# A change to a kernel

A Trainium2 kernel in Tile for eight cores. Each change is traced through the code before it is run; then its result is given, and at the end why.

## The inputs

From the reference program:

~~~python
D_MODEL = 1024
BATCH = 1
SEQ = 256
DEPTH = 1
CHUNK = 64
EPS = 1e-6
GLA_HEADS = 4
GLA_DK = 64
GLA_DV = 128
GLA_GATE_RANK = 16
GLA_GATE_TAU = 16.0
GLA_GATE_BIAS_INIT = 2.0
ATT_HEADS = 8
ATT_DH = 64
N_BACK_CHUNKS = 8
BAND_CHUNKS = N_BACK_CHUNKS + 1
REL_CLIP = 256
MASK_VALUE = -1e30
N_EXPERTS = 32
TOP_K = 4
D_FF = D_MODEL
SWIGLU_ALPHA = 1.702
SWIGLU_LIMIT = 7.0
MOE_BLOCK = 256
GLA_QK_W = GLA_HEADS * GLA_DK
GLA_V_W = GLA_HEADS * GLA_DV
ATT_W = ATT_HEADS * ATT_DH
MIX_W = GLA_V_W + ATT_W
IN_SIZES = (GLA_QK_W, GLA_QK_W, GLA_V_W, GLA_GATE_RANK, GLA_V_W, ATT_W, ATT_W, ATT_W)
IN_W = sum(IN_SIZES)
IN_SPLITS = [int(s) for s in np.cumsum(IN_SIZES)[:-1]]
kernel_name = "hybrid_gla_bandattn_moe_block"
_drawn_inputs = setup_float32
def setup_float32(seed: int = 0) -> dict:
    key = jax.random.key(0)
    ks = jax.random.split(key, 17)
    f32 = jnp.float32
    L, D = DEPTH, D_MODEL
    nrm = lambda k, shape, s: jax.random.normal(k, shape, f32) * s
    return {
        "x": nrm(ks[0], (BATCH, SEQ, D), 1.0),
        "norm1_g": 1.0 + nrm(ks[1], (L, D), 0.02),
        "w_in": nrm(ks[2], (L, D, IN_W), D ** -0.5),
        "gla_gate_up": nrm(ks[3], (L, GLA_GATE_RANK, GLA_QK_W), GLA_GATE_RANK ** -0.5),
        "gla_gate_bias": GLA_GATE_BIAS_INIT + nrm(ks[4], (L, GLA_QK_W), 0.1),
        "gla_norm_g": 1.0 + nrm(ks[5], (L, GLA_DV), 0.02),
        "q_norm_g": 1.0 + nrm(ks[6], (L, ATT_DH), 0.02),
        "k_norm_g": 1.0 + nrm(ks[7], (L, ATT_DH), 0.02),
        "rel_bias": nrm(ks[8], (L, ATT_HEADS, 2 * REL_CLIP + 1), 0.3),
        "w_out": nrm(ks[9], (L, MIX_W, D), MIX_W ** -0.5),
        "norm2_g": 1.0 + nrm(ks[10], (L, D), 0.02),
        "router_w": nrm(ks[11], (L, D, N_EXPERTS), D ** -0.5),
        "router_b": nrm(ks[12], (L, N_EXPERTS), 0.01),
        "moe_w_in": nrm(ks[13], (L, N_EXPERTS, D, 2 * D_FF), D ** -0.5),
        "moe_b_in": nrm(ks[14], (L, N_EXPERTS, 2 * D_FF), 0.01),
        "moe_w_out": nrm(ks[15], (L, N_EXPERTS, D_FF, D), D_FF ** -0.5),
        "moe_b_out": nrm(ks[16], (L, N_EXPERTS, D), 0.01),
    }
def setup_float32(seed=0):
    import zlib
    import numpy as np
    out = dict(_drawn_inputs(seed))
    spreads = {}
    factors = {'q_norm_g': 3.012,
     'k_norm_g': 8.0,
     'moe_b_in': 8.0,
     'moe_b_out': 8.0,
     'gla_norm_g': 2.912,
     'router_b': 2.815}
    for name, (base, spread) in spreads.items():
        noise = np.random.default_rng([zlib.crc32(name.encode()), seed]).standard_normal(out[name].shape)
        drawn = base * np.exp(spread * noise) if base else spread * noise
        out[name] = __import__('jax').numpy.asarray(drawn.astype(out[name].dtype))
    for name, factor in factors.items():
        out[name] = (out[name] * factor).astype(out[name].dtype)
    return out
def setup_inputs():
    return {k: jnp.asarray(v).astype(jnp.bfloat16) for k, v in setup_float32(0).items()}
~~~

## The kernel

This version passes the check below.

~~~python
import contextlib
from concourse import mybir
import concourse.bass as bass
CORES = ("core_a", "core_b", "hbm")
BF = mybir.dt.bfloat16
FP = mybir.dt.float16
F32 = mybir.dt.float32
ACT = mybir.ActivationFunctionType
ALU = mybir.AluOpType
AX = mybir.AxisListType
GROUPS = [list(range(8))]
EPS = 1e-6
NE = 4
CAP = 64
RING = 15
WARM = 12
AHEAD = 3
def input_shard_spec():
    return {
        "rel_bias": (None, CORES, None),
        "moe_w_in": (None, CORES, None, None),
        "moe_w_out": (None, CORES, None, None),
        "moe_b_in": (None, CORES, None),
        "moe_b_out": (None, CORES, None),
    }
def kernel(tc, ins, outs):
    nc = tc.nc
    V, S, G, T = nc.vector, nc.scalar, nc.gpsimd, nc.tensor
    out = outs[0]
    x = ins["x"][0]
    w_in = ins["w_in"][0]
    w_out = ins["w_out"][0]
    with contextlib.ExitStack() as es, tc.sbuf_pool(name="sb", bufs=1) as sb, tc.sbuf_pool(name="wr", bufs=RING) as wr, \
            tc.psum_pool(name="pp", bufs=8) as pp:
        def st(shape, dt, name, tag=None):
            return sb.tile(shape, dt, name=name, tag=tag or name)
        def ps(shape=(128, 512), dt=F32, name="ps"):
            return pp.tile(list(shape), dt, name=name, tag="ps")
        MA = st([128, 8, 256], FP, "MA")
        XA = st([128, 8, 256], FP, "XA")
        rf = st([128, 8, 256], FP, "rf")
        OA = st([128, 8, 256], FP, "OA")
        PIECES = [(0, 256), (512, 128), (768, 128)]
        Yp = [st([128, 8, n], FP, f"Y{col}") for col, n in PIECES]
        bufs = [MA, XA, rf, OA] + Yp
        cc = es.enter_context(tc.collective(replica_groups=GROUPS, shared_outs=[b[:] for b in bufs], sems=len(bufs)))
        recv = {id(b): s for b, s in zip(bufs, cc.sems)}
        def exchange(dst, src, **pattern):
            sem = recv[id(dst)]
            inc = cc.remote_dma_broadcast_einops(dst[:], src, remote_sem=sem, **pattern)
            cc.wait_inc(sem, inc, acquire=[dst[:]])
        def allgather(dst, src):
            exchange(dst, src, repeat="R p f -> S p R f")
        gr = st([16, 128], BF, "gr")
        S.dma_start(out=gr[0:8, :], in_=ins["norm1_g"][0].rearrange("(k p) -> k p", p=128))
        S.dma_start(out=gr[8:16, :], in_=ins["norm2_g"][0].rearrange("(k p) -> k p", p=128))
        xn = st([128, 2, 1024], BF, "xn", "A")
        for t in range(2):
            S.dma_start(out=xn[:, t, :], in_=x[128 * t:128 * t + 128, :])
        pid = nc.sync.partition_id()
        pidg = nc.gpsimd.partition_id()
        half = pid // 2
        par = pid % 2
        W = st([128, 8, 528], BF, "W", "W")
        wv = w_in.rearrange("(k p) n -> p k n", p=128)
        LR, QK, CC, OGQ = 0, 16, 144, 400
        cols = [(0, 1024 + 0 * pid, 16),
                (16, pid * 64 + 1552, 64),
                (80, pid * 64 + 2064, 64),
                (144, half * 64 + 256, 64),
                (208, pid * 64 + 512, 64),
                (272, pid * 64 + 576 - par * 128, 64),
                (336, pid * 64 + 2576, 64),
                (400, pid * 64 + 1040, 64),
                (464, half * 64, 64)]
        for d, off, n in cols:
            nc.sync.dma_start(out=W[:, :, d:d + n], in_=wv[:, :, bass.ds(off, n)])
        wo = st([128, 8, 128], BF, "wo")
        wov = w_out.rearrange("(h r p) n -> h p r n", h=2, p=64)
        for h in range(2):
            nc.sync.dma_start(out=wo[64 * h:64 * h + 64, :, :], in_=wov[h][:, :, bass.ds(pid * 128, 128)])
        xsl = st([128, 2, 128], BF, "xsl")
        pv = nc.vector.partition_id()
        V.tensor_copy(xsl[:], xn[:, :, bass.ds(pv * 128, 128)])
        ht = st([128, 2, 128], BF, "ht")
        gqk = st([128, 1], BF, "gqk")
        gn = st([64, 1], BF, "gn")
        up = st([32, 64], BF, "up")
        rw = st([128, 8, 32], BF, "rw")
        rbb = st([128, 32], BF, "rbb")
        bi = st([128, 128], BF, "bi")
        bo = st([128, 256], BF, "bo")
        rel = ins["rel_bias"][0, 0]
        halfg = pidg // 2
        wi_d = ins["moe_w_in"][0].rearrange("e (k p) n -> e p k n", p=128)
        wo_d = ins["moe_w_out"][0].rearrange("e (k p) n -> e p k n", p=128)
        chunks = {}
        last = []
        def pace(inst):
            if len(last) >= AHEAD:
                tc.add_manual_dep(inst.ins, last[-AHEAD].ins.name,
                                  mybir.DependencyInfo(mybir.DependencyClass.Sync, mybir.DependencyReason.DATA),
                                  reason="bounded weight prefetch")
            last.append(inst)
        def load_in(e, c):
            w = wr.tile([128, 8, 512], BF, name="w", tag="w")
            for h in range(2):
                pace(nc.sync.dma_start(out=w[:, :, 256 * h:256 * h + 256],
                                       in_=wi_d[e][:, :, 1024 * h + 256 * c:1024 * h + 256 * c + 256]))
            chunks[("i", e, c)] = w
        def load_out(e, h):
            w = wr.tile([128, 8, 512], BF, name="w", tag="w")
            if (e, h) == (NE - 1, 1):
                for q in range(2):
                    for kh in range(q + 1):
                        ks = slice(4 * kh, 4 * kh + 4 if q else 8)
                        pace(nc.sync.dma_start(out=w[:, ks, 256 * q:256 * q + 256],
                                               in_=wo_d[e][:, ks, 512 + 256 * q:768 + 256 * q]))
            else:
                for q in range(2):
                    pace(nc.sync.dma_start(out=w[:, 4 * q:4 * q + 4, :], in_=wo_d[e][:, 4 * q:4 * q + 4, 512 * h:512 * h + 512]))
            chunks[("o", e, h)] = w
        order = []
        for e in range(NE):
            order += [(load_in, e, c) for c in range(4)] + [(load_out, e, h) for h in range(2)]
        for f, e, c in order[:RING]:
            f(e, c)
        def sel(dst, src, pattern, base, cm, op, fill):
            G.affine_select(out=dst, in_=src, compare_op=op, fill=fill, base=base, pattern=pattern, channel_multiplier=cm)
        nc.scalar.preload_act_table_set("natural_log_exp_and_others")
        idf = st([128, 128], F32, "idf")
        G.memset(idf[:], 0.0)
        sel(idf[:], idf[:], [[-1, 128]], 0, 1, ALU.not_equal, 1.0)
        idb = st([128, 128], BF, "idb")
        V.tensor_copy(idb[:], idf[:])
        idh = st([128, 128], FP, "idh")
        V.tensor_copy(idh[:], idf[:])
        jx = st([128, 128], BF, "jx")
        G.memset(jx[:], 0.0)
        sel(jx[:], jx[:], [[1, 128]], -127, 1, ALU.not_equal, 1.0)
        um = st([128, 128], F32, "um")
        G.memset(um[:], 1.0)
        sel(um[:], um[:], [[-1, 128]], 0, 1, ALU.is_gt, 0.0)
        V.memset(um[64:128, 0:64], 0.0)
        ind = st([128, 2], F32, "ind")
        V.memset(ind[:], 0.0)
        V.memset(ind[0:64, 0:1], 1.0)
        V.memset(ind[64:128, 1:2], 1.0)
        bd = st([128, 128], BF, "bd")
        V.memset(bd[:], 0.0)
        V.memset(bd[0:64, 0:64], 1.0 / 64)
        V.memset(bd[64:128, 64:128], 1.0 / 64)
        m128 = st([128, 64], BF, "m128")
        V.memset(m128[:], 1.0 / 128)
        mcol = st([128, 1], BF, "mcol")
        V.memset(mcol[:], 1.0 / 1024)
        tri = st([128, 128], BF, "tri")
        G.memset(tri[:], 1.0)
        sel(tri[:], tri[:], [[1, 128]], 0, -1, ALU.is_gt, 0.0)
        ones = st([128, 128], BF, "ones")
        V.memset(ones[:], 1.0)
        mrow = st([128, 128], BF, "mrow")
        V.memset(mrow[:], 0.0)
        V.memset(mrow[0:1, 0:64], 1.0)
        mneg = st([128, 64], BF, "mneg")
        V.memset(mneg[:], -1e30)
        io = st([128, CAP], F32, "io")
        G.iota(io[:], pattern=[[1, CAP]], base=0, channel_multiplier=0, allow_small_or_imprecise_dtypes=True)
        with nc.allow_non_contiguous_dma(reason="small per-partition parameters"):
            G.dma_start(out=up[0:16, :], in_=ins["gla_gate_up"][0][:, bass.ds(halfg * 64, 64)])
            G.dma_start(out=up[16:17, :], in_=ins["gla_gate_bias"][0][bass.ds(halfg * 64, 64)].rearrange("(o f) -> o f", o=1))
            G.dma_start(out=gqk[0:64, :], in_=ins["q_norm_g"][0].rearrange("(p o) -> p o", o=1))
            G.dma_start(out=gqk[64:128, :], in_=ins["k_norm_g"][0].rearrange("(p o) -> p o", o=1))
            G.dma_start(out=gn[:], in_=ins["gla_norm_g"][0][bass.ds((pidg % 2) * 64, 64)].rearrange("(p o) -> p o", o=1))
            src = rel[129:129 + 128]
            G.dma_start(out=ht[:].rearrange("p a b -> p (a b)"), in_=bass.AP(tensor=src.tensor, offset=src.offset, ap=[[1, 128], [1, 256]]))
            G.dma_start(out=rw[:], in_=ins["router_w"][0].rearrange("(k p) e -> p k e", p=128))
            rsrc = ins["router_b"][0]
            G.dma_start(out=rbb[:], in_=bass.AP(tensor=rsrc.tensor, offset=rsrc.offset, ap=[[0, 128], [1, 32]]))
        G.memset(bi[:], 0.0)
        G.memset(bo[:], 0.0)
        G.dma_start(out=bi[0:16 * NE, :], in_=ins["moe_b_in"][0].rearrange("e (m f) -> (e m) f", f=128))
        G.dma_start(out=bo[0:4 * NE, :], in_=ins["moe_b_out"][0].rearrange("e (b f) -> (e b) f", f=256))
        eps = st([128, 1], F32, "eps")
        V.memset(eps[:], EPS)
        def rsqrt(dst, src, scale=1.0):
            S.activation(dst, src, ACT.Ln, bias=eps[0:dst.shape[0], :], scale=scale)
            S.activation(dst, dst, ACT.Exp, scale=-0.5)
        p = ps((128, 16), BF)
        T.transpose(p[:], gr[:], idb[0:16, 0:16])
        g12 = st([128, 16], F32, "g12")
        V.tensor_copy(g12[:], p[:])
        g1, g2f = g12[:, 0:8], g12[:, 8:16]
        junk = st([128, 1024], BF, "junk", "E")
        ss = st([128, 2], F32, "ss")
        rr = st([128, 2], F32, "rr")
        xs = st([128, 2, 1024], FP, "xs", "B")
        xT = st([128, 8, 256], FP, "xT", "C")
        for t in range(2):
            S.activation(junk[:], xn[:, t, :], ACT.Square, accum_out=ss[:, t:t + 1])
            rsqrt(rr[:, t:t + 1], ss[:, t:t + 1], 1.0 / 1024)
            V.tensor_scalar(out=xs[:, t, :], in0=xn[:, t, :], scalar1=rr[:, t:t + 1], scalar2=None, op0=ALU.mult)
            for hk in range(2):
                p = ps((128, 4, 128), FP)
                for k in range(4):
                    T.transpose(p[:, k, :], xs[:, t, (4 * hk + k) * 128:(4 * hk + k + 1) * 128], idh[:])
                V.tensor_tensor(out=xT[:, 4 * hk:4 * hk + 4, 128 * t:128 * t + 128], in0=p[:],
                                in1=g1[:, 4 * hk:4 * hk + 4].unsqueeze(2).to_broadcast([128, 4, 128]), op=ALU.mult)
        pw = ps()
        for i in range(WARM):
            T.matmul(pw[:], idh[:], xs[:, 0, 0:512], start=True, stop=True)
        def projT(c0, m):
            p = ps((m, 256))
            for k in range(8):
                T.matmul(p[:], W[:, k, c0:c0 + m], xT[:, k, :], start=(k == 0), stop=(k == 7))
            return p
        lrT = st([32, 256], FP, "lrT")
        V.memset(lrT[:], 1.0)
        p = projT(LR, 16)
        V.tensor_copy(lrT[0:16, :], p[:])
        pqk = projT(QK, 128)
        pz = ps((128, 2, 64))
        for t in range(2):
            T.matmul(pz[:, t, :], lrT[0:17, 128 * t:128 * t + 128], up[0:17, :], start=True, stop=True)
        z = st([128, 2, 64], F32, "z")
        na = st([128, 2, 64], F32, "na")
        V.tensor_copy(z[:], pz[:])
        V.scalar_tensor_tensor(out=na[:], in0=z[:], scalar=-1.0, in1=z[:], op0=ALU.mult, op1=ALU.min)
        S.activation(na[:], na[:], ACT.Exp)
        S.activation(na[:], na[:], ACT.Ln, bias=1.0)
        V.scalar_tensor_tensor(out=z[:], in0=z[:], scalar=0.0, in1=na[:], op0=ALU.min, op1=ALU.subtract)
        gqf = st([128, 1], F32, "gqf")
        V.tensor_scalar(out=gqf[0:64, :], in0=gqk[0:64, :], scalar1=0.125, scalar2=None, op0=ALU.mult)
        V.tensor_copy(gqf[64:128, :], gqk[64:128, :])
        sqb = st([128, 256], BF, "sqb")
        S.activation(sqb[:], pqk[:], ACT.Square)
        pms = ps((128, 256))
        T.matmul(pms[:], bd[:], sqb[:], start=True, stop=True)
        rq = st([128, 256], F32, "rq")
        rsqrt(rq[:], pms[:])
        qT = st([64, 256], FP, "qT")
        kT = st([64, 256], FP, "kT")
        V.scalar_tensor_tensor(out=qT[:], in0=pqk[0:64, :], scalar=gqf[0:64, :], in1=rq[0:64, :], op0=ALU.mult, op1=ALU.mult)
        V.scalar_tensor_tensor(out=kT[:], in0=pqk[64:128, :], scalar=gqf[64:128, :], in1=rq[64:128, :], op0=ALU.mult, op1=ALU.mult)
        pc_ = ps((128, 2, 256))
        for t in range(2):
            for k in range(8):
                T.matmul(pc_[:, t, :], xT[:, k, 128 * t:128 * t + 128], W[:, k, CC:CC + 256], start=(k == 0), stop=(k == 7))
        vv = st([128, 2, 192], FP, "vv")
        S.copy(vv[:], pc_[:, :, 64:256])
        pc = ps((128, 2, 64))
        pt = ps((64, 4))
        for t in range(2):
            T.matmul(pc[:, t, :], um[:], z[:, t, :], start=True, stop=True)
            T.matmul(pt[:, 2 * t:2 * t + 2], z[:, t, :], ind[:], start=True, stop=True)
        ed = st([128, 2, 64], F32, "ed")
        S.activation(ed[:], pc[:], ACT.Exp, scale=1.0 / 16)
        dec = st([64, 4], F32, "dec")
        S.activation(dec[:], pt[:], ACT.Exp, scale=1.0 / 16)
        kd = st([128, 2, 2, 64], FP, "kd")
        V.memset(kd[:], 0.0)
        for c in range(2):
            r = slice(64 * c, 64 * c + 64)
            V.tensor_tensor(out=kd[r, :, c, :], in0=pc_[r, :, 0:64], in1=ed[r, :, :], op=ALU.mult)
        pr = [None, None]
        sm = st([128, 2], F32, "sm")
        nm = st([128, 2], F32, "nm")
        for t in range(2):
            p = ps((128, 256))
            w = 128 * (t + 1)
            for kt in range(t + 1):
                T.matmul(p[:, 128 * kt:128 * kt + 128], ht[:, t - kt, :], jx[:], start=(kt == 0), stop=False)
            T.matmul(p[:, w - 64:w], mrow[:], mneg[:], start=False, stop=False)
            T.matmul(p[:, 0:w], qT[:, 128 * t:128 * t + 128], kT[:, 0:w], start=False, stop=True)
            V.tensor_reduce(out=nm[:, t:t + 1], in_=p[:, 0:w], axis=AX.X, op=ALU.max, negate=True)
            pe = st([128, w], FP, f"pe{t}")
            S.activation(pe[:], p[:, 0:w], ACT.Exp, bias=nm[:, t:t + 1], accum_out=sm[:, t:t + 1])
            pr[t] = pe
        pogq = projT(OGQ, 128)
        gqT = st([64, 256], F32, "gqT")
        S.activation(gqT[:], pogq[64:128, :], ACT.Copy, scale=0.125)
        gnf = st([64, 1], F32, "gnf")
        V.tensor_copy(gnf[:], gn[:])
        sg = st([64, 256], F32, "sg")
        V.tensor_scalar(out=sg[:], in0=pogq[0:64, :], scalar1=-1.0, scalar2=40.0, op0=ALU.mult, op1=ALU.min)
        S.activation(sg[:], sg[:], ACT.Exp)
        S.activation(sg[:], sg[:], ACT.Ln, bias=1.0)
        S.activation(sg[:], sg[:], ACT.Exp, scale=-1.0)
        V.scalar_tensor_tensor(out=sg[:], in0=pogq[0:64, :], scalar=gnf[:], in1=sg[:], op0=ALU.mult, op1=ALU.mult)
        pu = ps((64, 4, 128))
        for t in range(2):
            for c in range(2):
                T.matmul(pu[:, 2 * t + c, :], kd[:, t, c, :], vv[:, t, 0:128], start=True, stop=True)
        sf = st([64, 4, 128], F32, "sf")
        V.tensor_copy(sf[:, 0, :], pu[:, 0, :])
        for n in range(1, 4):
            V.scalar_tensor_tensor(out=sf[:, n, :], in0=sf[:, n - 1, :], scalar=dec[:, n:n + 1], in1=pu[:, n, :],
                                   op0=ALU.mult, op1=ALU.add)
        po = ps((128, 256))
        for n in range(4):
            T.matmul(po[:, 64 * n:64 * n + 64], sf[:, n, :], gqT[:, 64 * n:64 * n + 64], start=True, stop=True)
        V.reciprocal(sm[:], sm[:])
        p = ps((128, 3, 128), FP)
        for t in range(2):
            V.tensor_scalar(out=pr[t][:], in0=pr[t][:], scalar1=sm[:, t:t + 1], scalar2=None, op0=ALU.mult)
            for kt in range(t + 1):
                T.transpose(p[:, t + kt, :], pr[t][:, 128 * kt:128 * kt + 128], idh[:])
        pT = st([128, 3, 128], FP, "pT")
        V.tensor_copy(pT[:], p[:])
        mixT = st([128, 256], FP, "mixT")
        p = ps((128, 256))
        T.matmul(p[64:128, 0:128], vv[:, 0, 128:192], pT[:, 0, :], start=True, stop=True)
        T.matmul(p[64:128, 128:256], vv[:, 0, 128:192], pT[:, 1, :], start=True, stop=False)
        T.matmul(p[64:128, 128:256], vv[:, 1, 128:192], pT[:, 2, :], start=False, stop=True)
        S.copy(mixT[64:128, :], p[64:128, :])
        sqo = st([128, 256], BF, "sqo")
        S.activation(sqo[:], po[:], ACT.Square)
        pss = ps((64, 256))
        T.matmul(pss[:], m128[:], sqo[:], start=True, stop=True)
        t1 = st([64, 256], F32, "t1")
        V.tensor_tensor(out=t1[:], in0=po[0:64, :], in1=sg[:], op=ALU.mult)
        rg = st([64, 256], F32, "rg")
        rsqrt(rg[:], pss[:])
        V.tensor_tensor(out=mixT[0:64, :], in0=t1[:], in1=rg[:], op=ALU.mult)
        allgather(MA, mixT[:])
        px = ps((128, 256))
        for t in range(2):
            T.matmul(px[:, 128 * t:128 * t + 128], xsl[:, t, :], idb[:], start=(t == 0), stop=False)
        for r in range(8):
            T.matmul(px[:], wo[:, r, :], MA[:, r, :], start=False, stop=(r == 7))
        x1h = st([128, 256], FP, "x1h")
        V.tensor_copy(x1h[:], px[:])
        x1f = st([128, 256], F32, "x1f")
        S.copy(x1f[:], px[:])
        allgather(XA, x1h[:])
        x1n = st([128, 2, 128], F32, "x1n")
        p = ps((128, 2, 128))
        for t in range(2):
            T.transpose(p[:, t, :], x1f[:, 128 * t:128 * t + 128], idf[:])
        V.tensor_copy(x1n[:], p[:])
        grw = st([128, 8, 32], FP, "grw")
        V.tensor_tensor(out=grw[:], in0=rw[:], in1=g2f[:].unsqueeze(2).to_broadcast([128, 8, 32]), op=ALU.mult)
        sqx = st([128, 8, 256], BF, "sqx", "E")
        S.activation(sqx[:, 0:4, :], XA[:, 0:4, :], ACT.Square)
        V.tensor_tensor(out=sqx[:, 4:8, :], in0=XA[:, 4:8, :], in1=XA[:, 4:8, :], op=ALU.mult)
        plg = ps((128, 2, 32))
        psq = ps((128, 2))
        for t in range(2):
            for k in range(8):
                T.matmul(plg[:, t, :], XA[:, k, 128 * t:128 * t + 128], grw[:, k, :], start=(k == 0), stop=(k == 7))
        for t in range(2):
            for k in range(8):
                T.matmul(psq[:, t:t + 1], sqx[:, k, 128 * t:128 * t + 128], mcol[:], start=(k == 0), stop=(k == 7))
        r2 = st([128, 2], F32, "r2")
        rsqrt(r2[:], psq[:])
        lg = st([128, 2, 32], F32, "lg")
        m8 = st([128, 2, 8], F32, "m8")
        mk = st([128, 2, 32], BF, "mk")
        nm0 = st([128, 2], F32, "nm0")
        gt = st([128, 2, 32], F32, "gt")
        for t in range(2):
            V.scalar_tensor_tensor(out=lg[:, t, :], in0=plg[:, t, :], scalar=r2[:, t:t + 1], in1=rbb[:], op0=ALU.mult, op1=ALU.add)
            V.max(out=m8[:, t, :], in_=lg[:, t, :])
            V.tensor_scalar(out=mk[:, t, :], in0=lg[:, t, :], scalar1=m8[:, t, 3:4], scalar2=None, op0=ALU.is_ge)
        V.tensor_scalar(out=nm0[:], in0=m8[:, :, 0], scalar1=-1.0, scalar2=None, op0=ALU.mult)
        pp_ = ps((128, 2, 32))
        T.matmul(pp_[:, 0, :], tri[:], mk[:, 0, :], start=True, stop=True)
        T.matmul(pp_[:, 1, :], ones[:], mk[:, 0, :], start=True, stop=False)
        T.matmul(pp_[:, 1, :], tri[:], mk[:, 1, :], start=False, stop=True)
        pos = st([128, 2, 32], F32, "pos")
        V.tensor_scalar(out=pos[:], in0=mk[:], scalar1=-1024.0, scalar2=1024.0, op0=ALU.mult, op1=ALU.add)
        V.tensor_tensor(out=pos[:], in0=pos[:], in1=pp_[:], op=ALU.add)
        NS = NE * CAP
        pos4 = st([128, 2, NE], F32, "pos4")
        V.tensor_copy(pos4[:], pos[:, :, bass.ds(pv * NE, NE)])
        se = st([128, 2, NE, CAP], FP, "se")
        for t in range(2):
            V.tensor_tensor(out=se[:, t], in0=io[:].unsqueeze(1).to_broadcast([128, NE, CAP]),
                            in1=pos4[:, t, :].unsqueeze(2).to_broadcast([128, NE, CAP]), op=ALU.is_equal)
        H = st([128, 2, 1024], FP, "H", "B")
        for t in range(2):
            p = ps((128, 8, 128), FP)
            for k in range(8):
                T.transpose(p[:, k, :], XA[:, k, 128 * t:128 * t + 128], idh[:])
            S.activation(H[:, t, :], p[:].rearrange("p k f -> p (k f)"), ACT.Copy, scale=r2[:, t:t + 1])
        hg = st([128, 8, NS], FP, "hg", "C")
        for pq in range(2):
            for kq in range(2):
                p = ps((128, 4, 128))
                for k in range(4):
                    for t in range(2):
                        T.matmul(p[:, k, :], H[:, t, 128 * (4 * kq + k):128 * (4 * kq + k) + 128],
                                 se[:, t, 2 * pq:2 * pq + 2, :].rearrange("p e s -> p (e s)"), start=(t == 0), stop=(t == 1))
                V.tensor_tensor(out=hg[:, 4 * kq:4 * kq + 4, 128 * pq:128 * pq + 128], in0=p[:],
                                in1=g2f[:, 4 * kq:4 * kq + 4].unsqueeze(2).to_broadcast([128, 4, 128]), op=ALU.mult)
        for t in range(2):
            S.activation(gt[:, t, :], lg[:, t, :], ACT.Exp, bias=nm0[:, t:t + 1])
        V.tensor_tensor(out=gt[:], in0=gt[:], in1=mk[:], op=ALU.mult)
        gsum = st([128, 2], F32, "gsum")
        V.tensor_reduce(out=gsum[:], in_=gt[:], axis=AX.X, op=ALU.add)
        V.reciprocal(gsum[:], gsum[:])
        V.tensor_tensor(out=gt[:], in0=gt[:], in1=gsum[:].unsqueeze(2).to_broadcast([128, 2, 32]), op=ALU.mult)
        gt4 = st([128, 2, NE], F32, "gt4")
        V.tensor_copy(gt4[:], gt[:, :, bass.ds(pv * NE, NE)])
        pcn = ps((128, 32))
        for t in range(2):
            T.matmul(pcn[:], ones[:], mk[:, t, :], start=(t == 0), stop=(t == 1))
        cmx = st([128, 1], F32, "cmx")
        V.tensor_reduce(out=cmx[:], in_=pcn[:], axis=AX.X, op=ALU.max)
        cmi = st([128, 1], mybir.dt.int32, "cmi")
        V.tensor_copy(cmi[:], cmx[:])
        pfx = st([128, 2, 1024], FP, "pfx", "A")
        G.memset(pfx[:], 0.0)
        XS = 256 - CAP
        fullest = nc.values_load(cmi[0:1, 0:1], min_val=0, max_val=256)
        with tc.If(fullest > CAP):
            iox = st([128, XS], F32, "iox", "vv")
            hx = MA[:].rearrange("p r f -> p (r f)")[:, 0:8 * XS].rearrange("p (k f) -> p k f", k=8)
            sx = MA[:].rearrange("p r f -> p (r f)")[:, 8 * XS:10 * XS].rearrange("p (t f) -> p t f", t=2)
            ax = XA[:].rearrange("p r f -> p (r f)")[:, 0:8 * XS].rearrange("p (k f) -> p k f", k=8)
            G.iota(iox[:], pattern=[[1, XS]], base=CAP, channel_multiplier=0, allow_small_or_imprecise_dtypes=True)
            for e in range(NE):
                for t in range(2):
                    V.tensor_scalar(out=sx[:, t, :], in0=iox[:], scalar1=pos4[:, t, e:e + 1], scalar2=None, op0=ALU.is_equal)
                for k in range(8):
                    p = ps((128, XS))
                    for t in range(2):
                        T.matmul(p[:], H[:, t, 128 * k:128 * k + 128], sx[:, t, :], start=(t == 0), stop=(t == 1))
                    V.tensor_scalar(out=hx[:, k, :], in0=p[:], scalar1=g2f[:, k:k + 1], scalar2=None, op0=ALU.mult)
                for t in range(2):
                    V.tensor_scalar(out=sx[:, t, :], in0=sx[:, t, :], scalar1=gt4[:, t, e:e + 1], scalar2=None, op0=ALU.mult)
                sxT = st([64, 3, 2, 128], FP, "sxT", "sgt")
                for b in range(3):
                    p = ps((64, 2, 128), FP)
                    for t in range(2):
                        T.transpose(p[:, t, :], sx[:, t, 64 * b:64 * b + 64], idh[:])
                    V.tensor_copy(sxT[:, b, :, :], p[:])
                for c in range(4):
                    wx = st([128, 8, 512], BF, "wx", "W")
                    for h in range(2):
                        G.dma_start(out=wx[:, :, 256 * h:256 * h + 256], in_=wi_d[e][:, :, 1024 * h + 256 * c:1024 * h + 256 * c + 256])
                    for m in range(2):
                        pq = []
                        for h in range(2):
                            p = ps((128, XS))
                            row = 16 * e + 8 * h + 2 * c + m
                            T.matmul(p[:], bi[:], idb[:, row:row + 1].to_broadcast([128, XS]), start=True, stop=False)
                            for k in range(8):
                                T.matmul(p[:], wx[:, k, 256 * h + 128 * m:256 * h + 128 * m + 128], hx[:, k, :], start=False, stop=(k == 7))
                            pq.append(p)
                        gs2 = st([128, 2, XS], F32, "gs2", "sg3")
                        gx, sx_ = gs2[:, 0, :], gs2[:, 1, :]
                        lx = st([128, XS], F32, "lx", "rq")
                        V.tensor_scalar(out=gx, in0=pq[0][:], scalar1=7.0, scalar2=None, op0=ALU.min)
                        S.activation(sx_, gx, ACT.Sigmoid, scale=1.702)
                        V.tensor_scalar(out=lx[:], in0=pq[1][:], scalar1=7.0, scalar2=-7.0, op0=ALU.min, op1=ALU.max)
                        V.scalar_tensor_tensor(out=lx[:], in0=lx[:], scalar=1.0, in1=gx, op0=ALU.add, op1=ALU.mult)
                        V.tensor_tensor(out=ax[:, 2 * c + m, :], in0=lx[:], in1=sx_, op=ALU.mult)
                for h in range(2):
                    wx = st([128, 8, 512], BF, "wx", "W")
                    G.dma_start(out=wx[:], in_=wo_d[e][:, :, 512 * h:512 * h + 512])
                    yx = st([64, 3, 512], FP, "yx", "E")
                    for b in range(3):
                        p = ps((64, 512))
                        for q in range(2):
                            row = 4 * e + 2 * h + q
                            T.matmul(p[:, 256 * q:256 * q + 256], idb[:, row:row + 1].to_broadcast([128, 64]), bo[:], start=(q == 0), stop=False)
                        for k in range(8):
                            T.matmul(p[:], ax[:, k, 64 * b:64 * b + 64], wx[:, k, :], start=False, stop=(k == 7))
                        S.copy(yx[:, b, :], p[:])
                    for t in range(2):
                        p = ps((128, 512))
                        for b in range(3):
                            T.matmul(p[:], sxT[:, b, t, :], yx[:, b, :], start=(b == 0), stop=(b == 2))
                        d = pfx[:, t, 512 * h:512 * h + 512]
                        V.tensor_tensor(out=d, in0=d, in1=p[:], op=ALU.add)
        sgt = st([128, 2, NE - 1, 2, CAP], FP, "sgt")
        for t in range(2):
            for dup in range(2):
                V.tensor_tensor(out=sgt[:, t, :, dup, :], in0=se[:, t, 0:NE - 1, :],
                                in1=gt4[:, t, 0:NE - 1].unsqueeze(2).to_broadcast([128, NE - 1, CAP]), op=ALU.mult)
        sT = st([128, NE - 1, 2, 128], FP, "sT")
        p = ps((128, NE - 1, 2, 128), FP)
        for e in range(NE - 1):
            for t in range(2):
                T.transpose(p[:, e, t, :], sgt[:, t, e, :, :].rearrange("p d s -> p (d s)"), idh[:])
        V.tensor_copy(sT[:], p[:])
        W2 = st([128, 4096], FP, "W2", "W")
        sT3 = W2[:, 0:2048].rearrange("p (r t f) -> p r t f", r=8, t=2)
        for t in range(2):
            sg3 = sb.tile([128, 8, 2, CAP], FP, name="sg3", tag="sg3")
            V.tensor_tensor(out=sg3[:, :, 0, :], in0=io[:].unsqueeze(1).to_broadcast([128, 8, CAP]),
                            in1=pos[:, t, NE - 1::NE].unsqueeze(2).to_broadcast([128, 8, CAP]), op=ALU.is_equal)
            V.tensor_tensor(out=sg3[:, :, 0, :], in0=sg3[:, :, 0, :],
                            in1=gt[:, t, NE - 1::NE].unsqueeze(2).to_broadcast([128, 8, CAP]), op=ALU.mult)
            G.tensor_copy(sg3[:, :, 1, :], sg3[:, :, 0, :])
            p = ps((128, 8, 128), FP)
            for r in range(8):
                T.transpose(p[:, r, :], sg3[:, r, :, :].rearrange("p d s -> p (d s)"), idh[:])
            V.tensor_copy(sT3[:, :, t, :], p[:])
        for f, e, c in order[RING:]:
            f(e, c)
        y = W2[:, 2048:2048 + 512 * (NE - 1)].rearrange("p (e h f) -> p e h f", e=NE - 1, h=2)
        pf = st([128, 2048], FP, "pf", "E")
        def expert_in(e):
            act = sb.tile([128, 8, CAP], FP, name="act", tag="act", bufs=2)
            for c in range(4):
                w = chunks[("i", e, c)]
                p = ps((128, 4, CAP))
                for m in range(4):
                    row = 16 * e + (8 if m >= 2 else 0) + 2 * c + m % 2
                    T.matmul(p[:, m, :], bi[:], idb[:, row:row + 1].to_broadcast([128, CAP]), start=True, stop=False)
                    for k in range(8):
                        T.matmul(p[:, m, :], w[:, k, 128 * m:128 * m + 128], hg[:, k, CAP * e:CAP * e + CAP], start=False, stop=(k == 7))
                gl = sb.tile([128, 2, CAP], F32, name="gl", tag="gl", bufs=2)
                sg_ = sb.tile([128, 2, CAP], F32, name="sg_", tag="sg_", bufs=2)
                ln = sb.tile([128, 2, CAP], F32, name="ln", tag="ln", bufs=2)
                V.tensor_scalar(out=gl[:], in0=p[:, 0:2, :], scalar1=7.0, scalar2=None, op0=ALU.min)
                S.activation(sg_[:], gl[:], ACT.Sigmoid, scale=1.702)
                V.tensor_scalar(out=ln[:], in0=p[:, 2:4, :], scalar1=7.0, scalar2=-7.0, op0=ALU.min, op1=ALU.max)
                V.scalar_tensor_tensor(out=ln[:], in0=ln[:], scalar=1.0, in1=gl[:], op0=ALU.add, op1=ALU.mult)
                V.tensor_tensor(out=act[:, 2 * c:2 * c + 2, :], in0=ln[:], in1=sg_[:], op=ALU.mult)
            return act
        def expert_out(e, act, w, c0, n, col, dst):
            p = ps((128, n))
            for j in range(2):
                row, f = 4 * e + (col + n * j) // 256, (col + n * j) % 256
                T.matmul(p[64 * j:64 * j + 64, :], idb[:, row:row + 1].to_broadcast([128, CAP]), bo[:, f:f + n], start=True, stop=False)
            for k in range(8):
                for j in range(2):
                    T.matmul(p[64 * j:64 * j + 64, :], act[:, k, :], w[:, k, c0 + n * j:c0 + n * j + n], start=False, stop=(k == 7))
            S.copy(dst, p[:])
        for e in range(NE - 1):
            act = expert_in(e)
            for h in range(2):
                expert_out(e, act, chunks[("o", e, h)], 0, 256, 512 * h, y[:, e, h, :])
        pfv = pf[:].rearrange("p (s t c) -> p t s c", s=8, t=2)
        for h in range(2):
            pj = [ps((128, 2, 256)) for j in range(2)]
            for t in range(2):
                for e in range(NE - 1):
                    for j in range(2):
                        T.matmul(pj[j][:, t, :], sT[64 * j:64 * j + 64, e, t, :], y[64 * j:64 * j + 64, e, h, :],
                                 start=(e == 0), stop=(e == NE - 2))
            for j in range(2):
                xv = pfx[:, :, 512 * h + 256 * j:512 * h + 256 * j + 256].rearrange("p t (s c) -> p t s c", c=128)
                V.tensor_tensor(out=pfv[:, :, 4 * h + 2 * j:4 * h + 2 * j + 2, :], in0=pj[j][:].rearrange("p t (s c) -> p t s c", c=128),
                                in1=xv, op=ALU.add)
        exchange(rf, pf[:].rearrange("p (s f) -> p s f", s=8), rearrange="R p S f -> S p R f")
        act = expert_in(NE - 1)
        p = ps((128, 256))
        for r in range(8):
            T.matmul(p[:], idh[:], rf[:, r, :], start=(r == 0), stop=(r == 7))
        ob = st([128, 256], FP, "ob")
        V.tensor_tensor(out=ob[:], in0=p[:], in1=x1n[:].rearrange("p t c -> p (t c)"), op=ALU.add)
        allgather(OA, ob[:])
        OAv = OA[:].rearrange("p r (t c) -> p t r c", t=2)
        e = NE - 1
        ot = st([128, 2, 1024], BF, "ot", "A")
        pieces = [(0, 256, 0, chunks[("o", e, 0)], 0), (512, 128, 256, chunks[("o", e, 1)], 0), (768, 128, 384, chunks[("o", e, 1)], 256)]
        for (col, n, o, w, c0), Y in zip(pieces, Yp):
            yt = st([128, n], FP, f"yt{o}")
            expert_out(e, act, w, c0, n, col, yt[:])
            allgather(Y, yt[:])
            if col < 768:
                pw = ps((128, n))
                for i in range(WARM):
                    T.matmul(pw[:], idh[:], yt[:], start=True, stop=True)
        for (col, n, o, w, c0), Y in zip(pieces, Yp):
            pj = [ps((128, 2, n)) for j in range(2)]
            for j in range(2):
                T.matmul(pj[j][:], idh[:], OAv[:, :, (col + n * j) // 128:(col + n * j + n) // 128, :], start=True, stop=False)
            for t in range(2):
                for r in range(8):
                    for j in range(2):
                        T.matmul(pj[j][:, t, :], sT3[64 * j:64 * j + 64, r, t, :], Y[64 * j:64 * j + 64, r, :], start=False, stop=(t == 1 and r == 7))
            V.tensor_copy(ot[:, :, col:col + n], pj[0][:])
            S.copy(ot[:, :, col + n:col + 2 * n], pj[1][:])
            nc.sync.dma_start(out=out[0].rearrange("(t p) c -> p t c", t=2)[:, :, col:col + 2 * n], in_=ot[:, :, col:col + 2 * n])
~~~

## The check

Each version is built for the chip and then run in the instruction-level simulator with its race detector on. The run must end, and the outputs must be finite and agree with the reference within bounds. A version can fail by a data race, a semaphore race, a deadlock, NaN or inf, wrong values, a read of memory that it has not written, or a refusal by the build. The simulator fills memory that was never written with NaN and refuses most reads of bytes that still belong to an earlier tile. Tile gives a tile its slot at its first write; tiles of one tag take their slots in the order in which the code first writes them, while other ready work may be reordered; a deadlock over slots is found when the kernel is built.

## Change 1, to the kernel above

~~~diff
--- before.py
+++ after.py
@@ -40,13 +40,15 @@
         XA = st([128, 8, 256], FP, "XA")
         rf = st([128, 8, 256], FP, "rf")
         OA = st([128, 8, 256], FP, "OA")
-        PIECES = [(0, 256), (512, 128), (768, 128)]
-        Yp = [st([128, 8, n], FP, f"Y{col}") for col, n in PIECES]
+        PIECES = [(256 * i, 128) for i in range(4)]
+        YA = st([128, 4, 8, 128], FP, "YA")
+        Yp = [YA[:, i] for i in range(4)]
+        YX = YA[:, 0:2].rearrange("p a r f -> p (a r f)").rearrange("p (r f) -> p r f", r=8)
         bufs = [MA, XA, rf, OA] + Yp
-        cc = es.enter_context(tc.collective(replica_groups=GROUPS, shared_outs=[b[:] for b in bufs], sems=len(bufs)))
+        cc = es.enter_context(tc.collective(replica_groups=GROUPS, shared_outs=[b[:] for b in bufs], sems=len(bufs) + 1))
         recv = {id(b): s for b, s in zip(bufs, cc.sems)}
-        def exchange(dst, src, **pattern):
-            sem = recv[id(dst)]
+        def exchange(dst, src, sem=None, **pattern):
+            sem = sem or recv[id(dst)]
             inc = cc.remote_dma_broadcast_einops(dst[:], src, remote_sem=sem, **pattern)
             cc.wait_inc(sem, inc, acquire=[dst[:]])
         def allgather(dst, src):
@@ -409,11 +411,11 @@
         V.tensor_reduce(out=cmx[:], in_=pcn[:], axis=AX.X, op=ALU.max)
         cmi = st([128, 1], mybir.dt.int32, "cmi")
         V.tensor_copy(cmi[:], cmx[:])
-        pfx = st([128, 2, 1024], FP, "pfx", "A")
-        G.memset(pfx[:], 0.0)
+        pfx = st([128, 8, 2, 128], FP, "pfx", "A")
         XS = 256 - CAP
         fullest = nc.values_load(cmi[0:1, 0:1], min_val=0, max_val=256)
         with tc.If(fullest > CAP):
+            G.memset(pfx[:], 0.0)
             iox = st([128, XS], F32, "iox", "vv")
             hx = MA[:].rearrange("p r f -> p (r f)")[:, 0:8 * XS].rearrange("p (k f) -> p k f", k=8)
             sx = MA[:].rearrange("p r f -> p (r f)")[:, 8 * XS:10 * XS].rearrange("p (t f) -> p t f", t=2)
@@ -472,35 +474,16 @@
                         p = ps((128, 512))
                         for b in range(3):
                             T.matmul(p[:], sxT[:, b, t, :], yx[:, b, :], start=(b == 0), stop=(b == 2))
-                        d = pfx[:, t, 512 * h:512 * h + 512]
-                        V.tensor_tensor(out=d, in0=d, in1=p[:], op=ALU.add)
-        sgt = st([128, 2, NE - 1, 2, CAP], FP, "sgt")
-        for t in range(2):
-            for dup in range(2):
-                V.tensor_tensor(out=sgt[:, t, :, dup, :], in0=se[:, t, 0:NE - 1, :],
-                                in1=gt4[:, t, 0:NE - 1].unsqueeze(2).to_broadcast([128, NE - 1, CAP]), op=ALU.mult)
-        sT = st([128, NE - 1, 2, 128], FP, "sT")
-        p = ps((128, NE - 1, 2, 128), FP)
-        for e in range(NE - 1):
-            for t in range(2):
-                T.transpose(p[:, e, t, :], sgt[:, t, e, :, :].rearrange("p d s -> p (d s)"), idh[:])
-        V.tensor_copy(sT[:], p[:])
-        W2 = st([128, 4096], FP, "W2", "W")
-        sT3 = W2[:, 0:2048].rearrange("p (r t f) -> p r t f", r=8, t=2)
-        for t in range(2):
-            sg3 = sb.tile([128, 8, 2, CAP], FP, name="sg3", tag="sg3")
-            V.tensor_tensor(out=sg3[:, :, 0, :], in0=io[:].unsqueeze(1).to_broadcast([128, 8, CAP]),
-                            in1=pos[:, t, NE - 1::NE].unsqueeze(2).to_broadcast([128, 8, CAP]), op=ALU.is_equal)
-            V.tensor_tensor(out=sg3[:, :, 0, :], in0=sg3[:, :, 0, :],
-                            in1=gt[:, t, NE - 1::NE].unsqueeze(2).to_broadcast([128, 8, CAP]), op=ALU.mult)
-            G.tensor_copy(sg3[:, :, 1, :], sg3[:, :, 0, :])
-            p = ps((128, 8, 128), FP)
+                        d = pfx[:, 4 * h:4 * h + 4, t, :]
+                        V.tensor_tensor(out=d, in0=d, in1=p[:].rearrange("p (s c) -> p s c", c=128), op=ALU.add)
+            exchange(YX, pfx[:].rearrange("p s t c -> p s (t c)"), sem=cc.sems[len(bufs)], rearrange="R p S f -> S p R f")
+            p = ps((128, 256))
             for r in range(8):
-                T.transpose(p[:, r, :], sg3[:, r, :, :].rearrange("p d s -> p (d s)"), idh[:])
-            V.tensor_copy(sT3[:, :, t, :], p[:])
+                T.matmul(p[:], idh[:], YX[:, r, :], start=(r == 0), stop=(r == 7))
+            xf = x1n[:].rearrange("p t c -> p (t c)")
+            V.tensor_tensor(out=xf, in0=xf, in1=p[:], op=ALU.add)
         for f, e, c in order[RING:]:
             f(e, c)
-        y = W2[:, 2048:2048 + 512 * (NE - 1)].rearrange("p (e h f) -> p e h f", e=NE - 1, h=2)
         pf = st([128, 2048], FP, "pf", "E")
         def expert_in(e):
             act = sb.tile([128, 8, CAP], FP, name="act", tag="act", bufs=2)
@@ -532,6 +515,32 @@
             S.copy(dst, p[:])
         for e in range(NE - 1):
             act = expert_in(e)
+            if e == 0:
+                sgt = st([128, 2, NE - 1, 2, CAP], FP, "sgt")
+                for t in range(2):
+                    for dup in range(2):
+                        V.tensor_tensor(out=sgt[:, t, :, dup, :], in0=se[:, t, 0:NE - 1, :],
+                                        in1=gt4[:, t, 0:NE - 1].unsqueeze(2).to_broadcast([128, NE - 1, CAP]), op=ALU.mult)
+                sT = st([128, NE - 1, 2, 128], FP, "sT")
+                p = ps((128, NE - 1, 2, 128), FP)
+                for e in range(NE - 1):
+                    for t in range(2):
+                        T.transpose(p[:, e, t, :], sgt[:, t, e, :, :].rearrange("p d s -> p (d s)"), idh[:])
+                V.tensor_copy(sT[:], p[:])
+                W2 = st([128, 4096], FP, "W2", "W")
+                sT3 = W2[:, 0:2048].rearrange("p (r t f) -> p r t f", r=8, t=2)
+                y = W2[:, 2048:2048 + 512 * (NE - 1)].rearrange("p (e h f) -> p e h f", e=NE - 1, h=2)
+                for t in range(2):
+                    sg3 = sb.tile([128, 8, 2, CAP], FP, name="sg3", tag="sg3")
+                    V.tensor_tensor(out=sg3[:, :, 0, :], in0=io[:].unsqueeze(1).to_broadcast([128, 8, CAP]),
+                                    in1=pos[:, t, NE - 1::NE].unsqueeze(2).to_broadcast([128, 8, CAP]), op=ALU.is_equal)
+                    V.tensor_tensor(out=sg3[:, :, 0, :], in0=sg3[:, :, 0, :],
+                                    in1=gt[:, t, NE - 1::NE].unsqueeze(2).to_broadcast([128, 8, CAP]), op=ALU.mult)
+                    G.tensor_copy(sg3[:, :, 1, :], sg3[:, :, 0, :])
+                    p = ps((128, 8, 128), FP)
+                    for r in range(8):
+                        T.transpose(p[:, r, :], sg3[:, r, :, :].rearrange("p d s -> p (d s)"), idh[:])
+                    V.tensor_copy(sT3[:, :, t, :], p[:])
             for h in range(2):
                 expert_out(e, act, chunks[("o", e, h)], 0, 256, 512 * h, y[:, e, h, :])
         pfv = pf[:].rearrange("p (s t c) -> p t s c", s=8, t=2)
@@ -543,9 +552,11 @@
                         T.matmul(pj[j][:, t, :], sT[64 * j:64 * j + 64, e, t, :], y[64 * j:64 * j + 64, e, h, :],
                                  start=(e == 0), stop=(e == NE - 2))
             for j in range(2):
-                xv = pfx[:, :, 512 * h + 256 * j:512 * h + 256 * j + 256].rearrange("p t (s c) -> p t s c", c=128)
-                V.tensor_tensor(out=pfv[:, :, 4 * h + 2 * j:4 * h + 2 * j + 2, :], in0=pj[j][:].rearrange("p t (s c) -> p t s c", c=128),
-                                in1=xv, op=ALU.add)
+                d, src = pfv[:, :, 4 * h + 2 * j:4 * h + 2 * j + 2, :], pj[j][:].rearrange("p t (s c) -> p t s c", c=128)
+                if j:
+                    S.copy(d, src)
+                else:
+                    V.tensor_copy(d, src)
         exchange(rf, pf[:].rearrange("p (s f) -> p s f", s=8), rearrange="R p S f -> S p R f")
         act = expert_in(NE - 1)
         p = ps((128, 256))
@@ -557,15 +568,11 @@
         OAv = OA[:].rearrange("p r (t c) -> p t r c", t=2)
         e = NE - 1
         ot = st([128, 2, 1024], BF, "ot", "A")
-        pieces = [(0, 256, 0, chunks[("o", e, 0)], 0), (512, 128, 256, chunks[("o", e, 1)], 0), (768, 128, 384, chunks[("o", e, 1)], 256)]
+        pieces = [(col, n, col, chunks[("o", e, col // 512)], col % 512) for col, n in PIECES]
         for (col, n, o, w, c0), Y in zip(pieces, Yp):
             yt = st([128, n], FP, f"yt{o}")
             expert_out(e, act, w, c0, n, col, yt[:])
             allgather(Y, yt[:])
-            if col < 768:
-                pw = ps((128, n))
-                for i in range(WARM):
-                    T.matmul(pw[:], idh[:], yt[:], start=True, stop=True)
         for (col, n, o, w, c0), Y in zip(pieces, Yp):
             pj = [ps((128, 2, n)) for j in range(2)]
             for j in range(2):
~~~

### Trace

1. The diff, hunk by hunk.
   - `PIECES` becomes four entries (0, 256, 512, 768), each of width 128. One tile `YA` [128,4,8,128] FP replaces the three Y tiles. `Yp` holds views of it, and `YX` views its first two blocks as [128,8,256].
   - `sems` becomes `len(bufs) + 1`, and `exchange` takes an optional `sem`.
   - `pfx` becomes [128,8,2,128]; its memset moves into the `tc.If`.
   - In the If, the accumulation is reindexed. An exchange into `YX`, eight matmuls and an add into `x1n` follow.
   - The `sgt`/`sT`/`W2`/`sT3`/`sg3`/`y` block moves into the `for e in range(NE - 1)` loop, under `if e == 0:`.
   - The `pf` evacuation loses its `pfx` addend and is split between `S.copy` and `V.tensor_copy`.
   - `pieces` is computed from `PIECES`; the warm matmuls after each piece go away.

2. Sizes and semaphores. `YA` takes 4·8·128·2 = 8192 bytes per partition; the old tiles took 8·(256+128+128)·2 = 8192. `bufs` has 4 + 4 = 8 entries, so 9 semaphores exist and `cc.sems[len(bufs)]` is index 8, which `zip(bufs, cc.sems)` leaves unassigned. The objects in `Yp` stay alive in the list, so the `id(b)` keys remain valid. `YX` has no key, but `sem or recv[id(dst)]` never evaluates the lookup when a semaphore is given. Space and keys are settled.

3. `YX` against `YA`. The first two blocks hold 2·8·128 = 2048 elements, equal to 8·256, contiguous. Could a peer's later Y piece land on `YX` before this core's eight reads? The PE queue puts the peer's `rf` matmuls before its final `expert_out`, those need `pf` from every core, and this core's `pf` comes from matmuls that follow the `YX` ones in its own PE order. The Trainium skill's TensorE page says matmuls start and complete in program order, so the chain holds. The branch condition counts every expert's tokens over the same gathered `XA`, so all cores branch alike.

4. `pfx` moved. Is it read outside the If any more? The `xv` line is deleted, and the only other uses are `d = pfx[:, 4 * h:4 * h + 4, t, :]` and the exchange source, both after `G.memset(pfx[:], 0.0)` inside the If. For h=1, t=1 the slice is [128,4,128], matching `p` rearranged from 512 columns. No read is left without its writer.

5. The new pieces. Trip 0: col 0, n 128, chunk ("o",3,0), c0 0. Trip 1: col 256, the same chunk, c0 256. Trip 3: col 768, chunk ("o",3,1), c0 256; j=1 reads columns 384..511 of 512. In `expert_out`, col 768 gives row 4·3+3 = 15 and f = 0 or 128. The final matmul takes `OAv` block (768+128)//128 = 7. All within bounds. Removing the warm matmuls removes no reader that another line relies on.

6. The `pf` copies: PSUM sources, an SBUF destination, on ScalarE and VectorE, both of which may read PSUM. `pj[0]` and `pj[1]` are separate tiles, hence separate banks. Legal.

7. The moved block. It stands inside `for e in range(NE - 1):`, after `act = expert_in(e)`, and contains `for e in range(NE - 1):` around the transposes. Is the outer `e` still 0 when the block ends? Python has one `e` here. The inner loop runs 0, 1, 2 and leaves `e` at 2. The remaining lines, `W2`, `sT3`, `y` and the `sg3` loop over `t` and `r`, never set `e` back.

8. Running the outer loop by hand.
   - Trip 0: `act = expert_in(0)`; the block runs and e is 2. Then `expert_out(e, act, chunks[("o", e, h)], 0, 256, 512 * h, y[:, e, h, :])` uses chunk ("o",2,h), bias rows of expert 2, and writes `y[:, 2, h, :]`.
   - Trip 1: the iterator sets e = 1; `y[:, 1]` is written.
   - Trip 2: e = 2; `y[:, 2]` is written again.
   So `y[:, 0, :, :]` is written by nobody, and chunks ("o",0,0) and ("o",0,1) have no reader.

9. Does that cause a deadlock in the ring first? Chunk ("o",2,0) is number 16 in `order`; ("o",2,1) is number 17. Chunks ("i",0,1) and ("i",0,2) have their readers in `expert_in(0)`, ahead of the trip-0 `expert_out` on the PE queue. Chunk ("i",0,0) is also read in `expert_in(0)`. The loads can therefore arrive, and slots 4 and 5 without readers hold nothing back. No cycle appears.

10. The reader of the gap. With h=0, e=0, j=0 the combine does `T.matmul(pj[j][:, t, :], sT[64 * j:64 * j + 64, e, t, :], y[64 * j:64 * j + 64, e, h, :], ...)`, that is `W2` elements 2048..2303, bytes 4096..4607 per partition. Does any other line write them under `W2`? `sT3` covers elements 0..2047; `y[:, 1]` starts at 2048+512·2/2·1 = 2560, where `y` has shape e=3, h=2, f=256, so expert 0 owns elements 2048..2559. Nothing covers those. The slot of tag "W" last held `W`, 8·528·2 = 8448 bytes, or `wx` if the If ran, so these bytes are still an earlier tile's.

11. Weighing. Every other new access closes; the riskiest, `YX`, by step 3. Step 10 is certain on every schedule and every core. Trip 0's wrong pairing of `act` 0 with expert 2's weights is overwritten in trip 2, so it is not what shows. The forecast is a refused read at the first combine matmul over `y[:, 0]`; finite wrong values would be the result only if stale bytes were allowed through.

Verdict before the run: it reads memory that it has not written, or goes out of bounds (chance of passing: 2 in 100).

### Result

The version read memory that it had not written, or went out of bounds.

~~~text
concourse.bass_interp.WorkerFailure: Worker process crashed during simulation: 1 (exit code 1), 2 (exit code 1), 3 (exit code 1), 4 (exit code 1), 5 (exit code 1), 6 (exit code 1), 7 (exit code 1), 8 (exit code 1)
Worker 1 raised RuntimeError: Attempt to read data for sbuf tensor W2_2379 (id: 232) accessed memory that's potentially conflicting with
- W_121 (line 36, id: 13)
(The other workers' errors are in this exception's `raised`, and on stderr.)
~~~

## Trying a fix

Step 7, with steps 8 and 10, found it: the transposes' `for e in range(NE - 1):` leaves the outer `e` at 2, so `y[:, 0]` in `W2_2379` still belongs to `W_121`. The nested index needs its own name; no other moved loop sets `e`.

~~~diff
--- before.py
+++ after.py
@@ -524,7 +524,7 @@
                 sT = st([128, NE - 1, 2, 128], FP, "sT")
                 p = ps((128, NE - 1, 2, 128), FP)
-                for e in range(NE - 1):
+                for i in range(NE - 1):
                     for t in range(2):
-                        T.transpose(p[:, e, t, :], sgt[:, t, e, :, :].rearrange("p d s -> p (d s)"), idh[:])
+                        T.transpose(p[:, i, t, :], sgt[:, t, i, :, :].rearrange("p d s -> p (d s)"), idh[:])
                 V.tensor_copy(sT[:], p[:])
                 W2 = st([128, 4096], FP, "W2", "W")
~~~

With `i` in the transposes, trip 0 keeps `e` at 0, so `expert_out` reads chunks ("o",0,h) and writes `y[:, 0]` before the combine. Every part of `y` then has its own expert's output. No space or count changes, and slots 4 and 5 of the ring regain their readers before later loads need them. The risk left is a fault hidden behind the refused read, in the four final exchanges or the views of `YA`; it looks small. Chance of passing: 90 in 100.

The patched version passed the check.

The run passed, so the refused read is gone and no second fault showed under this check; the patched version was not run on a chip. The patch cures the fault. It gives up nothing of the change and adds no order. Renaming the outer loop's variable, together with its uses in `expert_in`, the `if` and `expert_out`, would serve as well. Neither the pass nor any other run tested a hunk alone.

## Why change 1 failed

The deciding rule, that the simulator refuses most reads of bytes that still belong to an earlier tile, comes from the stated check; that nothing writes the part of `y` for expert 0 comes from the code, since Python gives both loops one variable.

In the passing kernel the same transposes stood before the expert loop, whose header then set `e` afresh. A chip would be harmed too (not run): the code would combine stale weight bytes in place of expert 0's output.

The trace in hindsight. Steps 7, 8 and 10 decided it, and they hold.

Step 1 misreads one deletion: the warm matmuls stood under `if col < 768:`, so they followed two of the three pieces, not each one. Nothing in the verdict turns on it.

Step 3 gave no ground for the `rf` matmuls preceding the final `expert_out` on the PE queue: both write tiles of tag `ps`, and tiles of one tag take their slots in the order in which the code first writes them. The failing run stopped before testing that. The patched version passed with the same lines, but the message names `W_121` and not `wx`, which the `tc.If` arm would have written over the same bytes; this suggests that the arm did not run, so the pass is no evidence for this step. The failing version was built and reached the simulator, which confirms step 9's claim that no build deadlock comes first.

To carry over. When a block is moved into a Python loop, check whether any loop inside it reuses the outer loop's variable, and run the first trip by hand to see which index the later lines then write.
